# A change to a kernel

A Trainium2 kernel in raw Bass. Each change is traced through the code before it is run; then its result is given, and at the end why.

## The inputs

From the reference program:

~~~python
D_MODEL = 1024
BATCH = 1
SEQ = 512
DEPTH = 2
CHUNK = 64
N_A_LAYERS = DEPTH // 2
N_B_LAYERS = DEPTH - N_A_LAYERS
GMLP_BLOCK = 128
GMLP_WIDTH = D_MODEL
GMLP_GROUPS = 8
GMLP_GROUP_DIM = GMLP_WIDTH // GMLP_GROUPS
ATTN_HEADS = 16
HEAD_DIM = D_MODEL // ATTN_HEADS
LEFT_CHUNKS = 8
BAND_CHUNKS = LEFT_CHUNKS + 1
BAND = BAND_CHUNKS * CHUNK
REL_CLIP = 256
FFN_HIDDEN = 4 * D_MODEL
RMS_EPS = 1e-6
LN_EPS = 1e-5
NEG_INF = -1e30
DEPTH_2 = 1
Q_BLOCK = 128
ROPE_THETA = 10000.0
EPS = 1e-6
GN_EPS = 1e-5
NEG_BIG = -1e30
A_HEADS = 8
A_HEAD_DIM = 64
IDX_HEADS = 8
IDX_DIM = 64
TOPK_MAX = 256
A_WIDTH = A_HEADS * A_HEAD_DIM
R_HEADS = 4
R_QK_DIM = 128
R_V_DIM = 256
R_WIDTH = R_HEADS * R_V_DIM
D_FF = 2816
PLE_DIM = 256
IN_WIDTH = sum(IN_SPLITS)
_drawn_inputs = setup_inputs
def setup_inputs(seed=0):
    out = dict(first_inputs(seed))
    for name, value in second_inputs(seed + 1).items():
        if name != "x":
            out[name + "_2"] = value
    return out
def setup_inputs(seed=0):
    import zlib
    import numpy as np
    out = dict(_drawn_inputs(seed))
    spreads = {}
    factors = {'a_ln_b': 6.324,
     'ffn1_norm_2': 8.0,
     'mix_norm_2': 4.918,
     'ret_gn_2': 8.0,
     'ffn2_norm_2': 8.0,
     'ple_norm_2': 64.0,
     'p_2': 3.166,
     'w_ple_gate_2': 4.689,
     'w_ple_proj_2': 3.167}
    for name, (base, spread) in spreads.items():
        noise = np.random.default_rng([zlib.crc32(name.encode()), seed]).standard_normal(out[name].shape)
        drawn = base * np.exp(spread * noise) if base else spread * noise
        out[name] = __import__('jax').numpy.asarray(drawn.astype(out[name].dtype))
    for name, factor in factors.items():
        out[name] = (out[name] * factor).astype(out[name].dtype)
    return out
~~~

## The kernel

This version passes the check below. Parts that the changes do not touch are left out, as marked.

~~~python
from contextlib import ExitStack, contextmanager
import concourse.bass as bass
from concourse import mybir
F32 = mybir.dt.float32
F32R = mybir.dt.float32r
I32 = mybir.dt.int32
ALU = mybir.AluOpType
ACT = mybir.ActivationFunctionType
AX = mybir.AxisListType.X
P = 128
SEQ = 512
D = 1024
DT = D // P
TT = SEQ // P
# ... lines 15 to 17 left out
HD = 64
# ... lines 19 to 39 left out
FIRST = {name: sum(n for _, n in PRODUCTS[:k]) for k, (name, _) in enumerate(PRODUCTS)}
UNITS = sum(n for _, n in PRODUCTS)
def weight_plan():
    full = UNIT
    last = groups_of(FFN_B)[-1] * P
# ... lines 45 to 50 left out
    assert sum(n * len(c) for n, c in plan) == UNITS
    return plan
def unit_widths():
    return [w for times, widths in weight_plan() for _ in range(times) for w in widths]
POOL_RANGES = ((256, 295),)
AHEAD = 8
# ... lines 57 to 62 stand in the diff
            return (u - zero) % (2 * SLOTS)
    out = FIRST["mix_out"]
    if u >= out:
# ... lines 66 to 85 left out
def loop(eng, times, counts):
    counts = [(c, per) for c, per in counts if per]
    starts = [c.n for c, _ in counts]
# ... lines 89 to 96 left out
def program(nc, xT, weights, gains, cols, bs, wsT, rel, pos, ident_d, decay, pT, out):
    with ExitStack() as ctx:
        def at(name, kb, shape, dt=F32):
            return nc.alloc_sbuf_tensor_at(name, shape, dt, offset=16512 + int(kb * 1024))
        H = at("H", 0, [P, DT, SEQ])
        M = at("M", 16, [P, DT, SEQ])
        VT = at("VT", 16, [P, TT, D])
# ... lines 104 to 115 left out
        AQIQ = at("AQIQ", 64, [P, 8, SEQ])
        AK = at("AK", 80, [P, SEQ])
        IK = at("IK", 82, [P, SEQ])
        AVW = at("AVW", 84, [P, TT, P])
        SC = at("SC", 86, [P, 1280])
        MK = at("MK", 91, [P, 1280])
# ... lines 122 to 137 left out
        WLX = [at(f"WLX{n}", kb, [P, UNIT], F32R) for n, kb in enumerate((188, 92, 192, 196))]
        R1 = at("R1", 144, [P, DT, SEQ])
        BIAS = at("BIAS", 144, [P, 4, SEQ])
        KQ = at("KQ", 152, [P, 4, SEQ])
# ... lines 142 to 151 left out
        YAL = at("YAL", 168, [P, 4, SEQ], F32R)
        T = at("T", 176, [P, 4, SEQ])
        SS = at("SS", 184, [P, SEQ])
# ... lines 155 to 163 stand in the diff
        ONES = at("ONES", 202.5, [P, P])
        GAIN = at("GAIN", 203, [P, 15 * DT])
        COL = at("COL", 203.5, [P, 3 * DT])
# ... lines 167 to 170 left out
        MV = at("MV", 204.25, [P, TT, 2])
        SD = at("SD", 204.3125, [P, 4])
        RSD = at("RSD", 204.375, [P, 4])
        HALVES = (slice(0, SEQ // 2), slice(SEQ // 2, SEQ))
        COS64, SIN64, COS128, SIN128 = (ROT[:, n, :] for n in range(4))
        PS = ctx.enter_context(nc.psum_tensor("PS", [P, 8, SEQ], F32))
        def sem(name):
            return ctx.enter_context(nc.semaphore(name))
# ... lines 179 to 202 left out
        to_act, act_out = sem("to_act"), sem("act_out")
# ... lines 204 to 206 left out
        s_done2, x_done, e_done = sem("pair_scores_done"), sem("pair_biased"), sem("pair_exp_done")
        p_done, t_done2, pt_done = sem("pair_probs_ready"), sem("pair_transposed"), sem("pair_probs_t_ready")
        pv_done2, o_high, o_low = sem("pair_values_done"), sem("pair_high_ready"), sem("pair_low_ready")
# ... lines 210 to 218 left out
        sums_inverted, first_scaled = sem("sparse_sums_inverted"), sem("sparse_first_scaled")
        ya_high, ya_low = sem("sparse_high_ready"), sem("sparse_low_ready")
# ... lines 221 to 242 left out
        def n_of(t):
            return P * (t + 1)
        def off(t):
            return P * (t * (t + 1) // 2)
# ... lines 247 to 255 left out
        def pool_splits(u):
            return u >= UNITS or any(first <= u < end for first, end in POOL_RANGES)
        block = ctx.enter_context(nc.Block())
        @block.sync
        def _(sp):
            split = Count(weights_split)
            u = column = 0
            for times, widths in weight_plan():
                per = sum(widths)
                def body(i):
                    c = column
                    for s, w in enumerate(widths):
# ... lines 268 to 285 left out
        @block.gpsimd
        def _(pool):
# ... lines 288 to 306 left out
            for first, end in POOL_RANGES:
# ... lines 308 to 310 left out
                while u < end:
                    same = 1
                    while u + same * SLOTS + SLOTS <= end and \
# ... lines 314 to 321 left out
                    else:
                        n = min(SLOTS, end - u)
                        split_units(u, n)
                        u += n
        @block.tensor
        def _(pe):
# ... lines 328 to 332 left out
            def product(tiles, xh, xl, ready=None, after=None):
# ... lines 334 to 339 left out
                for k in range(tiles):
                    if ready is not None:
                        pe.wait_ge(ready.sem, ready.now(back=tiles - 1 - k))
                    w = slice(k * P, k * P + P)
# ... lines 344 to 353 left out
            def together(*units, before_last=None, high=None):
                first = split.n - SLOTS
                deepest = max(tiles for tiles, *_ in units)
                for k in range(deepest):
                    if k == deepest - 1 and before_last:
                        before_last()
                    if high:
                        pe.wait_ge(xh_ready, high(k))
                        w = slice(k * P, k * P + P)
                        for s, (tiles, xh, xl, ready) in enumerate(units):
# ... lines 364 to 366 left out
                            for n, part in enumerate(weights_of(first + s)):
# ... lines 368 to 370 left out
                        for s, (tiles, xh, xl, ready) in enumerate(units):
# ... lines 372 to 376 left out
                    for s, (tiles, xh, xl, ready) in enumerate(units):
# ... lines 378 to 383 left out
                        if all(ready is not before for *_, before in units[:s]):
# ... lines 385 to 417 left out
            def token_major_half(ready=None, before_last=None, high_now=None):
                first = split.n
                for q in range(4):
# ... lines 421 to 424 left out
                    for kk in range(2):
# ... lines 426 to 431 left out
                        for passes in ((XH, high), (XH, low)), ((XL, high),):
                            if ready is not None and passes[0][0] is XL:
                                pe.wait_ge(ready.sem, ready.now(back=DT - 1 - k))
                            for j in range(TT):
                                tok = slice(j * P, j * P + P)
# ... lines 437 to 455 left out
            def spread(bank_):
                pe.wait_ge(ri_ready, ri.next())
                for j in range(TT):
                    last = nc.tensor.matmul(PS[:, bank_, j * P:j * P + P],
                                            RT[:, TT + j:TT + j + 1].to_broadcast([P, P]), IDENT[:],
# ... lines 461 to 481 left out
            def stat_and_spread(src):
# ... lines 483 to 485 left out
                for j in range(TT):
                    last = nc.tensor.matmul(PS[:, 4 + j // 2, j % 2 * P:j % 2 * P + P],
                                            RT[:, TT + j:TT + j + 1].to_broadcast([P, P]), IDENT[:],
# ... lines 489 to 510 left out
            def first_half():
                for k in range(DT):
                    q, w = k // 2, slice(k % 2 * SEQ, k % 2 * SEQ + SEQ)
# ... lines 514 to 529 left out
            def second_half():
                for q in range(4):
# ... lines 532 to 534 left out
                    for j in range(TT):
                        if q == 0 and j == 2:
                            pe.wait_ge(root_ready, 1)
                        for kk in range(2):
                            k = 2 * q + kk
                            w = slice(kk * SEQ, kk * SEQ + SEQ)
# ... lines 541 to 545 left out
            def gate_unit(f):
# ... lines 547 to 551 left out
                for k in range(DT):
                    last = three_passes(u % SLOTS, u, slice(k * P, k * P + P), XH, XL, k, k == DT - 1)
# ... lines 554 to 562 left out
            def spatial(g):
# ... lines 564 to 568 left out
                for n in range(TT):
                    last = nc.tensor.matmul(PS[:, 4 + g % 4, n * P:n * P + P], VT[:, n, g * P:g * P + P],
                                            WST[:, g, :], start=True, stop=True)
                last.then_inc(gate_done, 1)
            def out_pass(u, k):
# ... lines 574 to 576 left out
                w = slice(k * P, k * P + P)
# ... lines 578 to 618 left out
            def kq_tile(j):
# ... lines 620 to 625 left out
                last = three_passes(kq_bank(n), n, slice(k * P, k * P + P), xh, xl, k, k == DT - 1)
# ... lines 627 to 630 left out
            def out_high(n, k):
                w = slice(k * P, k * P + P)
# ... lines 633 to 635 left out
            def out_low(n, k):
                w = slice(k * P, k * P + P)
                return nc.tensor.matmul(PS[:, out_bank(n), :].rearrange("p (t n) -> p t n", t=TT),
                                        weights_of(n)[0][:, w], OL[:, :, w], start=False, stop=(k == DT - 1))
            def out_tile(j):
                n, k = (out0 + j % 2, j // 2) if j < 2 * DT - 2 else (out0 + 2, j - 2 * DT + 2)
                if k == 0:
                    pe.wait_ge(weights_split, n + 1 + SLOTS)
                    pe.wait_ge(evacuated, n + 1 if n != out0 + 1 else out0 + SLOTS)
                    if n == out0 + 2:
                        pe.wait_ge(o_low, DT - 1)
                pe.wait_ge(o_low, k + 1)
                out_high(n, k)
                out_low(n, k)
            def filler(j):
                if j < 2 * DT * DT:
# ... lines 652 to 702 stand in the diff
            pe.wait_ge(o_low, DT)
            for n in range(out0, out0 + 3):
                out_low(n, DT - 1).then_inc(units_done, 1)
# ... lines 706 to 728 left out
            def transpose_avw():
                pe.wait_ge(evacuated, avw + 1 + SLOTS)
                for j in range(TT):
                    last = nc.tensor.transpose(PS[:, 7, j * P:j * P + P], T[:, 2, j * P:j * P + P], IDENT[:])
                last.then_inc(avw_done, 1)
            def index_pair(m):
                t, a = divmod(m, PAIRS)
# ... lines 736 to 741 left out
                for hh in range(2):
                    r = slice(hh * HD, hh * HD + HD)
                    nc.tensor.matmul(PS[:, 4 + m % 2 * 2 + hh, 0:n_of(t)], AQIQ[r, 4 + a, t * P:t * P + P],
                                     IK[r, 0:n_of(t)], start=True, stop=True).then_inc(index_done, 1)
            def beside_heads(j):
                if j == 3:
                    transpose_avw()
                if j % 2 == 1 and 0 <= j // 2 - 1 < TT * PAIRS:
# ... lines 750 to 757 left out
            def two_bank_tile(u, k, evacuations):
# ... lines 759 to 761 left out
                last = three_passes(2 + u % 2, u, slice(k * P, k * P + P), XH, XL, k, k == DT - 1)
# ... lines 763 to 767 left out
            def ret_scores(h):
# ... lines 769 to 773 left out
                for k in range(TT):
                    at_ = 256 if k == 3 else 0
                    nc.tensor.matmul(PS[:, 4 + min(k, 2), at_:at_ + SEQ - k * P], R1[:, 2 * h + 1, k * P:k * P + P],
                                     R1[:, 2 * h, k * P:SEQ], start=True, stop=True).then_inc(ret_s, 1)
            def ret_values(h):
# ... lines 779 to 782 left out
                for t in range(TT):
                    pe.wait_ge(ret_p, TT * h + t + 1)
                    for k in range(t + 1):
                        last = nc.tensor.matmul(PS[:, t // 2, t % 2 * 256:t % 2 * 256 + 256],
                                                T[:, k, (t - k) * P:(t - k + 1) * P],
                                                VT[:, k, h * 256:h * 256 + 256], start=(k == 0), stop=(k == t))
                    last.then_inc(ret_y, 1)
            def ret_transposes(h):
                for c in range(2):
                    for t in range(TT):
                        if c == 0:
                            pe.wait_ge(ret_n, TT * h + t + 1)
                        last = nc.tensor.transpose(PS[:, ret_bank(c), t * P:t * P + P],
                                                   YN[:, t, c * P:c * P + P], IDENT[:])
                    last.then_inc(ret_t, 1)
            ret_scores(0)
            for h in range(4):
                ret_gate(2 * h)
                ret_values(h)
                ret_gate(2 * h + 1)
# ... lines 803 to 858 stand in the diff
                pe.wait_ge(evacuated, bank.next())
                for k in range(DT):
                    w = slice(k * P, k * P + P)
# ... lines 862 to 869 left out
            ya = Count(ya_low, 4)
# ... lines 871 to 889 left out
        @block.scalar
        def _(act):
# ... lines 892 to 894 left out
            ta, me = Count(to_act), Count(act_self)
            sp_ = Count(spread_ready)
            act.dma_start(GAIN[:], gains).then_inc(in_gain, 16)
            for dst, src in ((COL, cols), (IDENT, ident_d)):
# ... lines 899 to 901 left out
            def split_high(u, turn=0):
# ... lines 903 to 907 left out
                act.wait_ge(landed[slot], turn * 16 + 16 * (u // SLOTS + 1))
# ... lines 909 to 923 left out
            def pre_norm(gs, free, ready, evacuates=None, halves=False):
                act.wait_ge(units_done, free + SLOTS)
                for t in range(DT):
# ... lines 927 to 930 left out
                    for n, (g, dst) in enumerate(gs):
                        part = HALVES[1] if t == 0 and halves else slice(0, SEQ)
# ... lines 933 to 956 left out
            def ffn(first, tiles, gated, tables=False):
# ... lines 958 to 960 left out
                def plain_units(u, n, turn):
                    for s in range(n):
# ... lines 963 to 967 left out
                        split_high(u + s + AHEAD, turn)
                def gated_units(u, n, turn):
                    for s in range(n):
                        act.wait_ge(evacuated, ev.next())
                        S.activation(T[:, 1, :], T[:, 0, :], ACT.Silu).then_inc(act_out, 1)
                        split_high(u + 2 * s + AHEAD, turn)
                        ev.next()
                        act.wait_ge(to_act, ta.next())
                        passed()
                        S.activation(HH[:, s, :], T[:, 2, :], ACT.Copy).then_inc(act_out, 1)
                        split_high(u + 2 * s + 1 + AHEAD, turn)
                def down_units(u, turn, tables=False):
                    for s in range(DT):
                        act.wait_ge(evacuated, ev.next())
                        if tables and s < 4:
                            act.wait_ge(to_act, ta.next())
                            S.activation(ROT[:, (1, 0, 3, 2)[s], :], ANG[:, 0, :], ACT.Sin).then_inc(act_out, 1)
                        split_high(u + s + AHEAD, turn)
# ... lines 986 to 995 left out
            S.activation(RECX[:, 0:1], GAIN[:, 0:1], ACT.Copy)
# ... lines 997 to 1005 left out
            def gelu_values(half):
                act.wait_ge(units_done, (half + 1) * SLOTS + SLOTS)
                for j in range(TT):
                    S.activation(VT[:, j, half * SEQ:half * SEQ + SEQ], PS[:, half * 4 + j, :],
                                 ACT.Gelu_apprx_tanh, scale=RT[:, TT + j:TT + j + 1]).then_inc(evacuated, 1)
            def gated_high(g):
                act.wait_ge(to_act, 3 + g)
# ... lines 1013 to 1025 left out
            act.wait_ge(to_act, ta.next())
            S.activation(SD[:], MV[:, :, 1], ACT.Sqrt, bias=col(C_EPS5)).then_inc(act_out, 1)
            split_high(12)
            split_high(13)
            act.wait_ge(to_act, ta.next())
            for j in range(TT):
                S.activation(VT[:, j, :], VT[:, j, :], ACT.Identity, bias=NMX[:, j:j + 1],
                             scale=RSD[:, j:j + 1]).then_inc(v_normed, 1)
# ... lines 1034 to 1066 left out
            def load_bias(p):
                h = slice(2 * p, 2 * p + 2)
                to = slice(p % 2 * 2, p % 2 * 2 + 2)
                act.dma_start(BIAS[CH:P, to, :], rel[CH:P, h, :]).then_inc(in_bias[p % 2], 16)
                act.dma_start(BIAS[0:CH, to, 0:SEQ - CH], rel[0:CH, h, 0:SEQ - CH]).then_inc(in_bias[p % 2], 16)
# ... lines 1072 to 1083 stand in the diff
                if v is not None:
                    act.wait_ge(units_done, min(v - SLOTS + 1, FIRST["att_out"]) + SLOTS)
                    split_high(v)
            act.wait_ge(units_done, FIRST["att_kq"] + SLOTS)
# ... lines 1088 to 1108 stand in the diff
            branch_squares(FIRST["att_out"], m=M2)
            branch_root()
            split_high(FIRST["ffn_a1"] - 1 + AHEAD)
# ... lines 1112 to 1135 left out
            def relus(first, last):
                for n in range(first, last):
# ... lines 1138 to 1141 left out
                    S.activation(RELU[:, n % 4, 0:n_of(t)], PS[:, 4 + n % 4, 0:n_of(t)], ACT.Relu)\
                     .then_inc(relu_done, 1)
            relus(0, 12)
            for t in range(TT):
                swap_halves(5 + t, heads + 6 + t, 32)
                act.wait_ge(scores_masked, t + 1)
                if t:
                    c = slice(off(t), off(t) + n_of(t))
                    S.activation(MK[:, c], SC[:, c], ACT.Copy).then_inc(work_copied, 1)
# ... lines 1151 to 1160 left out
            for h in range(4):
                ret_silu(2 * h)
                act.wait_ge(ret_mv, h + 1)
                S.activation(SD[:], MV[:, :, 1], ACT.Sqrt, bias=col(C_EPS5)).then_inc(ret_sd, 1)
# ... lines 1165 to 1168 left out
                    S.activation(RH[:, f, :], PS[:, ret_bank(c), :], ACT.Copy, scale=gain(G_RET, f))\
                     .then_inc(ret_high, 1)
            first_step, last_step = DT * TT, DT * TT + PAIRS * TT
# ... lines 1172 to 1205 stand in the diff
            for f in range(DT):
                u = FIRST["merge"] + 3 * f
                S.activation(merge_gate(f), merge_gate(f), ACT.Sigmoid).then_inc(ga_ready, 1)
# ... lines 1209 to 1242 left out
            for t in range(DT):
                act.wait_ge(to_act, ta.next())
                act.dma_start(out[:, t, :], R2[:, t, :]).then_inc(out_written, 16)
            act.wait_ge(out_written, 16 * DT)
        @block.vector
        def _(dve):
# ... lines 1249 to 1264 left out
            def split_low(u, turn=0):
# ... lines 1266 to 1270 left out
                dve.wait_ge(high_split, turn * SLOTS + u + 1)
# ... lines 1272 to 1310 left out
            def post_and_pre(g_out, gs, m, end):
                branch_rinv()
                for n, half in enumerate(HALVES):
# ... lines 1314 to 1318 left out
                for t in range(1, DT + 1):
# ... lines 1320 to 1333 left out
                    if t == 1:
                        split_low(end - 1 + AHEAD)
            def branch(u, added, m=M, shift=0):
                for t in range(DT):
                    src = unit(shift)
                    for n, part in enumerate(HALVES if t == DT - 1 else (slice(0, SEQ),)):
# ... lines 1340 to 1351 left out
            def ffn(first, tiles, gated, tail, tables=False):
# ... lines 1353 to 1358 left out
                def plain_units(u, n, turn):
                    for s in range(n):
# ... lines 1361 to 1364 left out
                        split_low(u + s + AHEAD, turn)
                def gated_units(u, n, turn):
                    for s in range(n):
                        src = unit()
                        V.tensor_tensor(T[:, 0, :], src, RI[:], ALU.mult).then_inc(evacuated, 1)
                        split_low(u + 2 * s + AHEAD, turn)
# ... lines 1371 to 1374 left out
                        V.tensor_tensor(T[:, 2, :], T[:, 3, :], T[:, 1, :], ALU.mult).then_inc(to_act, 1)
                        low(s, 2)
                        split_low(u + 2 * s + 1 + AHEAD, turn)
                def down_units(u, turn, added, tables=False):
                    for s in range(DT):
# ... lines 1380 to 1386 left out
                        split_low(u + s + AHEAD, turn)
# ... lines 1388 to 1397 left out
            def rotation_tables(step):
# ... lines 1399 to 1419 left out
                if step < 4:
                    V.tensor_scalar(a, a, PI_DOWN, -PI_DOWN, ALU.min, ALU.max).then_inc(to_act, 1)
# ... lines 1422 to 1446 left out
            def value_stats(half):
                for j in range(TT):
                    dve.wait_ge(evacuated, half * TT + j + 1 + SLOTS)
                    V.bn_stats(BN[:, j, half, :], VT[:, j, half * SEQ:half * SEQ + SEQ]).then_inc(dve_self, 1)
# ... lines 1451 to 1457 left out
            for j in range(TT):
                dve.wait_ge(dve_self, me.now(back=TT - 1 - j))
                last = V.bn_aggr(MV[:, j, :], BN[:, j, :, :])
# ... lines 1461 to 1467 stand in the diff
            def gate_bias():
                dve.wait_ge(rows_done, 1)
# ... lines 1470 to 1472 left out
            def gate(g):
# ... lines 1474 to 1476 left out
                if g >= 2:
                    dve.wait_ge(to_act, 2 + g - 1)
# ... lines 1479 to 1485 left out
                V.tensor_tensor(R1[:, g, :], t, R1[:, g, :], ALU.mult).then_inc(to_act, 1)
# ... lines 1487 to 1519 left out
            def token_major(half, to):
                first = done.n
                dve.wait_ge(units_done, done.next(4))
                for j in range(TT):
                    V.tensor_scalar(VT[:, j, half * SEQ:half * SEQ + SEQ], PS[:, (first + j) % SLOTS, :],
                                    RT[:, 4 + j:5 + j], None, ALU.mult).then_inc(evacuated, 1)
            token_major(0, VT)
# ... lines 1527 to 1531 left out
            token_major(1, VT)
            link(V.memset(BIAS[0:CH, :, SEQ - CH:SEQ], NEG))
            kq0, out0 = FIRST["att_kq"], FIRST["att_out"]
            def take_k(p):
                dve.wait_ge(units_done, done.next())
                V.tensor_tensor(KQ[:, p % 2, :], PS[:, kq_bank(kq0 + 2 * p), :], RI[:], ALU.mult).then_inc(evacuated, 1)
            def take_q(p):
                dve.wait_ge(units_done, done.next())
                V.scalar_tensor_tensor(KQ[:, 2 + p % 2, :], PS[:, kq_bank(kq0 + 2 * p + 1), :], HD ** -0.5, RI[:], ALU.mult, ALU.mult)\
                 .then_inc(evacuated, 1)
            def low_output(p):
                dve.wait_ge(o_high, p + 1)
                t = slice(p * P, p * P + P)
                V.tensor_tensor(OL[:, :, t], PS[:, p % 2, :].rearrange("p (t n) -> p t n", t=TT),
                                OH[:, p, :].rearrange("p (t n) -> p t n", t=TT).bitcast(F32), ALU.subtract)\
                 .then_inc(o_low, 1)
# ... lines 1548 to 1574 stand in the diff
                if ahead_of(s) is not None:
                    split_low(ahead_of(s))
            low_output(DT - 1)
# ... lines 1578 to 1601 left out
            cosine_part(0, COS64, HD ** -0.5)
            for n in range(4):
                cosine_part(n + 1, COS64, HD ** -0.5 if n < 3 else 1.0)
                sine_part(n, AQIQ[:, 4 + n, :], SIN64, HD ** -0.5)
# ... lines 1606 to 1612 left out
            link(V.tensor_copy(AVW[:].rearrange("p t n -> p (t n)"), PS[:, 7, :]))
            V.tensor_scalar(AVW[:, :, HD:HD + 8], AVW[:, :, HD:HD + 8], 8 ** -0.5, None, ALU.mult)\
             .then_inc(index_ready, 1)
            dve.wait_ge(index_ready, 1)
            def index_adds(t, first, last):
                s = SC[:, off(t):off(t) + n_of(t)]
                for h in range(first, last):
                    n = 8 * t + h
                    w = AVW[:, t, HD + h:HD + h + 1]
                    dve.wait_ge(relu_done, n + 1)
                    if h == 0:
                        V.tensor_scalar(s, RELU[:, n % 4, 0:n_of(t)], w, None, ALU.mult).then_inc(index_added, 1)
                    else:
                        dve.wait_ge(index_added, n)
                        V.scalar_tensor_tensor(s, RELU[:, n % 4, 0:n_of(t)], w, s, ALU.mult, ALU.add)\
                         .then_inc(index_added, 1)
                if last == 8:
                    dve.wait_ge(index_added, 8 * t + 8)
                    V.memset(s[0:CH, n_of(t) - CH:n_of(t)], NEG).then_inc(scores_masked, 1)
            def take(first, rounds):
                for r in range(first, first + rounds):
# ... lines 1634 to 1636 left out
                    work = MK[:, off(t):off(t) + n_of(t)]
# ... lines 1638 to 1640 left out
            for t in range(TT):
                cosine_part(5 + t, COS64, HD ** -0.5)
# ... lines 1643 to 1646 left out
                sine_part(5 + t, AQIQ[:, t, :], SIN64, HD ** -0.5)
# ... lines 1648 to 1651 left out
            sine_part(9, AK[:], SIN64, 1.0)
# ... lines 1653 to 1658 left out
            token_major(0, VT)
            take(32, 9)
            token_major(1, VT)
            def mask(t):
                c = slice(off(t), off(t) + n_of(t))
                ok = SC[:, c]
                link(V.tensor_scalar(ok, ok, 0.5 * NEG, None, ALU.is_gt))
                if t:
                    link(V.scalar_tensor_tensor(ok, MK[:, c], 0.5 * TAKEN, ok, ALU.is_lt, ALU.mult))
                V.tensor_scalar(MK[:, c], ok, -NEG, NEG, ALU.mult, ALU.add).then_inc(dve_self, 1)
# ... lines 1669 to 1671 left out
            def ret_decay(h):
                for k in range(TT):
                    n, at_ = SEQ - k * P, 256 if k == 3 else 0
                    dve.wait_ge(ret_s, TT * h + (k + 1 if k < 2 else TT))
                    V.tensor_tensor(T[:, k, 0:n], PS[:, 4 + min(k, 2), at_:at_ + n], DECAY[:, h, 0:n],
# ... lines 1677 to 1681 left out
            def ret_norm(h):
# ... lines 1683 to 1688 left out
                for t in range(TT):
                    dve.wait_ge(dve_self, me.now(back=TT - 1 - t))
                    last = V.bn_aggr(MV[:, t, :], BN[:, t, 0, :])
                last.then_inc(ret_mv, 1)
                dve.wait_ge(ret_sd, h + 1)
                link(V.reciprocal(RSD[:], SD[:]))
                for t in range(TT):
                    V.tensor_scalar(YN[:, t, :], y[t], MV[:, t, 0:1], RSD[:, t:t + 1],
# ... lines 1697 to 1724 left out
            first_step, last_step = DT * TT, DT * TT + PAIRS * TT
            def sparse_low(p):
                dve.wait_ge(ya_high, p + 1)
# ... lines 1728 to 1754 stand in the diff
            split_low(ga0 + DT - 1 + SLOTS)
            for f in range(DT):
                u = FIRST["merge"] + 3 * f
# ... lines 1758 to 1787 left out
            for t in range(DT):
# ... lines 1789 to 1793 left out
                for n, part in enumerate(HALVES if t == DT - 1 else (slice(0, SEQ),)):
# ... lines 1795 to 1802 left out
            for t in range(DT):
                V.scalar_tensor_tensor(R2[:, t, :], H[:, t, :], gain(G_B_FINAL, t), PS[:, 5, :], ALU.mult, ALU.mult)\
                 .then_inc(to_act, 1)
# ... lines 1806 to 1831 left out
        first = 0
# ... lines 1833 to 1851 left out
    w, at = [], 0
# ... lines 1853 to 1919 left out
~~~

## The check

Each version is built for the chip and then run in the instruction-level simulator with its race detector on. The run must end, and the outputs must be finite and agree with the reference within bounds. A version can fail by a data race, a semaphore race, a deadlock, NaN or inf, wrong values, a read of memory that it has not written, or a refusal by the build. The simulator fills memory that was never written with NaN and refuses most reads of bytes that still belong to an earlier tile.

## Change 1, to the kernel above

~~~diff
--- before.py
+++ after.py
@@ -57,6 +57,23 @@
 WIDE = ((0, 96, 0), (116, 256, 112))
 SPARE = (28, 124, 188, 331)
 PAIRS = 4
+BLOCKS = ((3,), (2, 0), (1,))
+TILE_OF = tuple(t for block in BLOCKS for t in block)
+START_OF = tuple(sum(t + 1 for t in block[:n]) for block in BLOCKS for n in range(len(block)))
+BLOCK_OF = tuple(b for b, block in enumerate(BLOCKS) for _ in block)
+def block_steps(b):
+    p, i = divmod(b, len(BLOCKS))
+    first = p * len(TILE_OF) + sum(len(block) for block in BLOCKS[:i])
+    return range(first, first + len(BLOCKS[i]))
+def block_of(s):
+    return s // len(TILE_OF) * len(BLOCKS) + BLOCK_OF[s % len(TILE_OF)]
+def place_of(s):
+    t, start = TILE_OF[s % len(TILE_OF)], START_OF[s % len(TILE_OF)]
+    return t, slice(start * P, (start + t + 1) * P)
+def block_width(b):
+    return P * sum(t + 1 for t in BLOCKS[b % len(BLOCKS)])
+def column_of(s, hh):
+    return block_of(s) % 2 * 4 + (s - block_steps(block_of(s))[0]) * 2 + hh
 def weight_slot(u):
     for first, end, zero in WIDE:
         if first <= u < end:
@@ -155,9 +172,9 @@
         RI = at("RI", 186, [P, SEQ])
         PROB = at("PROB", 188, [P, 2, 2, SEQ])
         PROBT = at("PROBT", 196, [P, 2, SEQ])
-        NMX = at("NMX", 203.875, [P, 4])
-        SUMX = at("SUMX", 203.90625, [P, 4])
-        RECX = at("RECX", 203.9375, [P, 4])
+        NMX = at("NMX", 203.875, [P, 8])
+        SUMX = at("SUMX", 203.90625, [P, 8])
+        RECX = at("RECX", 203.9375, [P, 8])
         ROT = at("ROT", 188, [P, 4, SEQ])
         POS = at("POS", 200, [P, SEQ], I32)
         IDENT = at("IDENT", 202, [P, P])
@@ -652,51 +669,59 @@
                     kq_tile(j)
                 elif j < 2 * DT * DT + 3 * (DT - 1):
                     out_tile(j - 2 * DT * DT)
-            def pair_scores(s):
-                p, t = divmod(s, TT)
-                if t == 0:
+            def pair_scores(b):
+                p = b // len(BLOCKS)
+                first = block_steps(b)[0]
+                if b % len(BLOCKS) == 0:
                     pe.wait_ge(evacuated, kq0 + 2 * p + 2 + SLOTS)
-                if s:
-                    pe.wait_ge(x_done, 2 * s)
+                if b:
+                    pe.wait_ge(x_done, 2 * first)
+                for s in block_steps(b):
+                    t, place = place_of(s)
+                    for hh in range(2):
+                        r = slice(hh * HD, hh * HD + HD)
+                        nc.tensor.matmul(PS[:, 4 + hh, place], KQ[r, 2 + p % 2, t * P:t * P + P],
+                                         KQ[r, p % 2, 0:n_of(t)], start=True, stop=True).then_inc(s_done2, 1)
+            def pair_transposes(b):
+                end = block_steps(b)[-1] + 1
                 for hh in range(2):
-                    r = slice(hh * HD, hh * HD + HD)
-                    nc.tensor.matmul(PS[:, 4 + hh, 0:n_of(t)], KQ[r, 2 + p % 2, t * P:t * P + P],
-                                     KQ[r, p % 2, 0:n_of(t)], start=True, stop=True).then_inc(s_done2, 1)
-            def pair_transposes(s):
-                t = s % TT
-                for hh in range(2):
-                    pe.wait_ge(p_done, 2 * s + hh + 1)
-                    if s:
-                        pe.wait_ge(pt_done, 2 * s - 1 + hh)
+                    pe.wait_ge(p_done, 2 * end - 1 + hh)
+                    if b:
+                        pe.wait_ge(pt_done, 2 * b - 1 + hh)
+                    for k in range(block_width(b) // P):
+                        last = nc.tensor.transpose(PS[:, 6 + hh, k * P:k * P + P],
+                                                   PROB[:, b % 2, hh, k * P:k * P + P], IDENT[:])
+                    last.then_inc(t_done2, 1)
+            def pair_values(b):
+                p = b // len(BLOCKS)
+                pe.wait_ge(pt_done, 2 * b + 2)
+                if b % len(BLOCKS) == 0 and p >= 2:
+                    pe.wait_ge(o_low, p - 1)
+                for s in block_steps(b):
+                    t, place = place_of(s)
                     for k in range(t + 1):
-                        last = nc.tensor.transpose(PS[:, 6 + hh, k * P:k * P + P],
-                                                   PROB[:, s % 2, hh, k * P:k * P + P], IDENT[:])
-                    last.then_inc(t_done2, 1)
-            def pair_values(s):
-                p, t = divmod(s, TT)
-                pe.wait_ge(pt_done, 2 * s + 2)
-                if t == 0 and p >= 2:
-                    pe.wait_ge(o_low, p - 1)
-                for k in range(t + 1):
-                    for hh in range(2):
-                        last = nc.tensor.matmul(PS[hh * HD:hh * HD + HD, p % 2, t * P:t * P + P],
-                                                VT[:, k, (2 * p + hh) * HD:(2 * p + hh) * HD + HD],
-                                                PROBT[:, hh, k * P:k * P + P], start=(k == 0), stop=(k == t))
-                        if k == t:
-                            last.then_inc(pv_done2, 1)
-            steps = DT * TT
+                        for hh in range(2):
+                            at_ = place.start + k * P
+                            last = nc.tensor.matmul(PS[hh * HD:hh * HD + HD, p % 2, t * P:t * P + P],
+                                                    VT[:, k, (2 * p + hh) * HD:(2 * p + hh) * HD + HD],
+                                                    PROBT[:, hh, at_:at_ + P], start=(k == 0), stop=(k == t))
+                            if k == t:
+                                last.then_inc(pv_done2, 1)
+            blocks = DT * len(BLOCKS)
+            tiles_of_block = (6, 6, 4)
             for j in range(2 * DT + 2):
                 filler(j)
-            for s in range(steps + 1):
-                j = 2 * DT + 2 + 4 * s
-                if s < steps:
-                    pair_scores(s)
-                if s:
-                    pair_transposes(s - 1)
-                for n in range(4):
+            j = 2 * DT + 2
+            for b in range(blocks + 1):
+                if b < blocks:
+                    pair_scores(b)
+                if b:
+                    pair_transposes(b - 1)
+                for n in range(tiles_of_block[b % len(BLOCKS)]):
                     filler(j + n)
-                if s:
-                    pair_values(s - 1)
+                j += tiles_of_block[b % len(BLOCKS)]
+                if b:
+                    pair_values(b - 1)
             pe.wait_ge(o_high, DT)
             for n in range(out0, out0 + 3):
                 out_high(n, DT - 1)
@@ -803,56 +828,63 @@
                 if h < 3:
                     ret_scores(h + 1)
                 ret_transposes(h)
-            first_step, last_step = DT * TT, DT * TT + PAIRS * TT
-            def sparse_scores(s):
-                p, t = divmod(s - first_step, TT)
-                if s == first_step:
+            first_step = DT * TT
+            first_block, last_block = DT * len(BLOCKS), (DT + PAIRS) * len(BLOCKS)
+            def sparse_scores(b):
+                p = b // len(BLOCKS) - DT
+                if b == first_block:
                     pe.wait_ge(ret_p, 4 * TT)
-                pe.wait_ge(x_done, 2 * s)
-                for hh in range(2):
-                    r = slice(hh * HD, hh * HD + HD)
-                    nc.tensor.matmul(PS[:, 4 + hh, 0:n_of(t)], AQIQ[r, p, t * P:t * P + P],
-                                     AK[r, 0:n_of(t)], start=True, stop=True).then_inc(s_done2, 1)
-            def sparse_transposes(s):
-                t = (s - first_step) % TT
-                if s == first_step:
+                pe.wait_ge(x_done, 2 * block_steps(b)[0])
+                for s in block_steps(b):
+                    t, place = place_of(s)
+                    for hh in range(2):
+                        r = slice(hh * HD, hh * HD + HD)
+                        nc.tensor.matmul(PS[:, 4 + hh, place], AQIQ[r, p, t * P:t * P + P],
+                                         AK[r, 0:n_of(t)], start=True, stop=True).then_inc(s_done2, 1)
+            def sparse_transposes(b):
+                end = block_steps(b)[-1] + 1
+                if b == first_block:
                     pe.wait_ge(ret_low, DT)
                 for hh in range(2):
                     if hh == 0:
-                        pe.wait_ge(first_scaled, s - first_step + 1)
+                        pe.wait_ge(first_scaled, end - first_step)
                     else:
-                        pe.wait_ge(p_done, first_step + s + 1)
-                    pe.wait_ge(pt_done, 2 * s - 1 + hh)
+                        pe.wait_ge(p_done, first_step + end)
+                    pe.wait_ge(pt_done, 2 * b - 1 + hh)
+                    for k in range(block_width(b) // P):
+                        last = nc.tensor.transpose(PS[:, 6 + hh, k * P:k * P + P],
+                                                   PROB[:, b % 2, hh, k * P:k * P + P], IDENT[:])
+                    last.then_inc(t_done2, 1)
+            def sparse_values(b):
+                p = b // len(BLOCKS) - DT
+                pe.wait_ge(pt_done, 2 * b + 2)
+                if b % len(BLOCKS) == 0 and p >= 2:
+                    pe.wait_ge(ya_low, p - 1)
+                for s in block_steps(b):
+                    t, place = place_of(s)
                     for k in range(t + 1):
-                        last = nc.tensor.transpose(PS[:, 6 + hh, k * P:k * P + P],
-                                                   PROB[:, s % 2, hh, k * P:k * P + P], IDENT[:])
-                    last.then_inc(t_done2, 1)
-            def sparse_values(s):
-                p, t = divmod(s - first_step, TT)
-                pe.wait_ge(pt_done, 2 * s + 2)
-                if t == 0 and p >= 2:
-                    pe.wait_ge(ya_low, p - 1)
-                for k in range(t + 1):
-                    for hh in range(2):
-                        last = nc.tensor.matmul(PS[hh * HD:hh * HD + HD, p % 2, t * P:t * P + P],
-                                                AVW[:, k, 0:HD], PROBT[:, hh, k * P:k * P + P],
-                                                start=(k == 0), stop=(k == t))
-                        if k == t:
-                            last.then_inc(pv_done2, 1)
+                        for hh in range(2):
+                            at_ = place.start + k * P
+                            last = nc.tensor.matmul(PS[hh * HD:hh * HD + HD, p % 2, t * P:t * P + P],
+                                                    AVW[:, k, 0:HD], PROBT[:, hh, at_:at_ + P],
+                                                    start=(k == 0), stop=(k == t))
+                            if k == t:
+                                last.then_inc(pv_done2, 1)
             def gate_a_tile(j):
                 if j < DT * DT:
                     u = ga0 + j // DT
                     two_bank_tile(u, j % DT, u - 1)
-            for s in range(first_step, last_step + 1):
-                j = 4 * (s - first_step)
-                if s < last_step:
-                    sparse_scores(s)
-                if s > first_step:
-                    sparse_transposes(s - 1)
-                for n in range(4):
+            j = 0
+            for b in range(first_block, last_block + 1):
+                if b < last_block:
+                    sparse_scores(b)
+                if b > first_block:
+                    sparse_transposes(b - 1)
+                for n in range(tiles_of_block[b % len(BLOCKS)]):
                     gate_a_tile(j + n)
-                if s > first_step:
-                    sparse_values(s - 1)
+                j += tiles_of_block[b % len(BLOCKS)]
+                if b > first_block:
+                    sparse_values(b - 1)
             def branch_b_product():
                 u = split.n - SLOTS
                 pe.wait_ge(weights_split, split.next())
@@ -1072,12 +1104,12 @@
             def high_output(p):
                 act.wait_ge(pv_done2, 2 * TT * (p + 1))
                 S.activation(OH[:, p, :], PS[:, p % 2, :], ACT.Copy).then_inc(o_high, 1)
-            def probs_out(s):
-                n = n_of(s % TT)
+            def probs_out(b):
+                n, first = block_width(b), block_steps(b)[0]
                 for hh in range(2):
-                    act.wait_ge(t_done2, 2 * s + hh + 1)
-                    if s:
-                        act.wait_ge(pv_done2, 2 * s - 1 + hh)
+                    act.wait_ge(t_done2, 2 * b + hh + 1)
+                    if b:
+                        act.wait_ge(pv_done2, 2 * first - 1 + hh)
                     S.activation(PROBT[:, hh, 0:n], PS[:, 6 + hh, 0:n], ACT.Copy).then_inc(pt_done, 1)
             def split_ahead(s):
                 v = ahead_of(s)
@@ -1088,21 +1120,22 @@
             load_bias(0)
             load_bias(1)
             for s in range(DT * TT):
-                p, t = divmod(s, TT)
-                if t == 1 and p:
+                p, turn = divmod(s, TT)
+                b = block_of(s)
+                if turn == 1 and p:
                     high_output(p - 1)
-                if s:
-                    probs_out(s - 1)
+                if s and s == block_steps(b)[0]:
+                    probs_out(b - 1)
                 for hh in range(2):
-                    c = s % 2 * 2 + hh
+                    c = column_of(s, hh)
                     act.wait_ge(x_done, 2 * s + hh + 1)
-                    x = PROB[:, s % 2, hh, 0:n_of(t)]
+                    x = PROB[:, b % 2, hh, place_of(s)[1]]
                     S.activation(x, x, ACT.Exp, bias=NMX[:, c:c + 1], scale=-1.0,
                                  accum_out=SUMX[:, c:c + 1]).then_inc(e_done, 1)
-                if t == TT - 1 and p + 2 < DT:
+                if turn == TT - 1 and p + 2 < DT:
                     load_bias(p + 2)
                 split_ahead(s)
-            probs_out(DT * TT - 1)
+            probs_out(DT * len(BLOCKS) - 1)
             high_output(DT - 1)
             for v in (6, 7):
                 split_high(FIRST["att_out"] + v)
@@ -1172,34 +1205,35 @@
             def sparse_high(p):
                 act.wait_ge(pv_done2, 2 * (first_step + TT * (p + 1)))
                 S.activation(YAH[:, p, :], PS[:, p % 2, :], ACT.Copy).then_inc(ya_high, 1)
-            def sparse_probs_out(s):
-                n = n_of((s - first_step) % TT)
+            def sparse_probs_out(b):
+                n, first = block_width(b), block_steps(b)[0]
                 for hh in range(2):
-                    act.wait_ge(t_done2, 2 * s + hh + 1)
-                    act.wait_ge(pv_done2, 2 * s - 1 + hh)
+                    act.wait_ge(t_done2, 2 * b + hh + 1)
+                    act.wait_ge(pv_done2, 2 * first - 1 + hh)
                     S.activation(PROBT[:, hh, 0:n], PS[:, 6 + hh, 0:n], ACT.Copy).then_inc(pt_done, 1)
             def split_behind(m):
                 act.wait_ge(evacuated, ga0 + m + 1 + SLOTS)
                 split_high(ga0 + m + SLOTS)
             for s in range(first_step, last_step):
-                p, t = divmod(s - first_step, TT)
-                if t == 1 and p:
+                p, turn = divmod(s - first_step, TT)
+                b = block_of(s)
+                if turn == 1 and p:
                     sparse_high(p - 1)
-                if s > first_step:
-                    sparse_probs_out(s - 1)
+                if s > first_step and s == block_steps(b)[0]:
+                    sparse_probs_out(b - 1)
                 for hh in range(2):
-                    c = s % 2 * 2 + hh
+                    c = column_of(s, hh)
                     act.wait_ge(x_done, 2 * s + hh + 1)
-                    x = PROB[:, s % 2, hh, 0:n_of(t)]
+                    x = PROB[:, b % 2, hh, place_of(s)[1]]
                     S.activation(x, x, ACT.Exp, bias=NMX[:, c:c + 1], scale=-1.0,
                                  accum_out=SUMX[:, c:c + 1]).then_inc(e_done, 1)
                 act.wait_ge(sums_inverted, s - first_step + 1)
-                c = s % 2 * 2
-                x = PROB[:, s % 2, 0, 0:n_of(t)]
+                c = column_of(s, 0)
+                x = PROB[:, b % 2, 0, place_of(s)[1]]
                 S.activation(x, x, ACT.Copy, scale=RECX[:, c:c + 1]).then_inc(first_scaled, 1)
-                if t % 2 == 1 and s > first_step + 2:
+                if turn % 2 == 1 and s > first_step + 2:
                     split_behind((s - first_step - 3) // 2)
-            sparse_probs_out(last_step - 1)
+            sparse_probs_out(block_of(last_step - 1))
             sparse_high(PAIRS - 1)
             split_behind(DT - 1)
             ev.n = SLOTS + FIRST["merge"]
@@ -1461,7 +1495,7 @@
             last.then_inc(to_act, 1)
             dve.wait_ge(act_out, ao.next())
             link(V.reciprocal(RSD[:], SD[:]))
-            V.scalar_tensor_tensor(NMX[:], MV[:, :, 0], -1.0, RSD[:], ALU.mult, ALU.mult).then_inc(to_act, 1)
+            V.scalar_tensor_tensor(NMX[:, 0:TT], MV[:, :, 0], -1.0, RSD[:], ALU.mult, ALU.mult).then_inc(to_act, 1)
             sp_.next()
             dve.wait_ge(ri_copied, rc.next())
             done.n = FIRST["gmlp_u"] + SLOTS
@@ -1548,27 +1582,28 @@
             take_k(0)
             take_q(0)
             for s in range(DT * TT):
-                p, t = divmod(s, TT)
+                p, turn = divmod(s, TT)
+                b, (t, place) = block_of(s), place_of(s)
                 n = n_of(t)
-                if t == 0:
+                if turn == 0:
                     dve.wait_ge(in_bias[p % 2], 32 * (p // 2 + 1))
                 for hh in range(2):
-                    c = s % 2 * 2 + hh
-                    dve.wait_ge(s_done2, 2 * s + hh + 1)
-                    if s >= 2:
-                        dve.wait_ge(t_done2, 2 * s - 3 + hh)
-                    V.tensor_tensor_reduce(PROB[:, s % 2, hh, 0:n], PS[:, 4 + hh, 0:n],
+                    c = column_of(s, hh)
+                    dve.wait_ge(s_done2, 2 * block_steps(b)[-1] + hh + 1)
+                    if b >= 2:
+                        dve.wait_ge(t_done2, 2 * b - 3 + hh)
+                    V.tensor_tensor_reduce(PROB[:, b % 2, hh, place], PS[:, 4 + hh, place],
                                            BIAS[:, p % 2 * 2 + hh, SEQ - n:SEQ],
                                            -1.0, 3e38, ALU.add, ALU.min, NMX[:, c:c + 1]).then_inc(x_done, 1)
-                if t == 1 and p < DT - 1:
+                if turn == 1 and p < DT - 1:
                     take_k(p + 1)
-                if t == 3 and p < DT - 1:
+                if turn == 3 and p < DT - 1:
                     take_q(p + 1)
-                if t == 1 and p:
+                if turn == 1 and p:
                     low_output(p - 1)
                 for hh in range(2):
-                    c = s % 2 * 2 + hh
-                    x = PROB[:, s % 2, hh, 0:n]
+                    c = column_of(s, hh)
+                    x = PROB[:, b % 2, hh, place]
                     dve.wait_ge(e_done, 2 * s + hh + 1)
                     link(V.reciprocal(RECX[:, c:c + 1], SUMX[:, c:c + 1]))
                     V.tensor_scalar(x, x, RECX[:, c:c + 1], None, ALU.mult).then_inc(p_done, 1)
@@ -1728,27 +1763,28 @@
                 V.tensor_tensor(YAL[:, p, :], PS[:, p % 2, :], YAH[:, p, :].bitcast(F32), ALU.subtract)\
                  .then_inc(ya_low, 1)
             for s in range(first_step, last_step):
-                p, t = divmod(s - first_step, TT)
+                p, turn = divmod(s - first_step, TT)
+                b, (t, place) = block_of(s), place_of(s)
                 n = n_of(t)
                 for hh in range(2):
-                    c = s % 2 * 2 + hh
-                    dve.wait_ge(s_done2, 2 * s + hh + 1)
-                    dve.wait_ge(t_done2, 2 * s - 3 + hh)
-                    V.tensor_tensor_reduce(PROB[:, s % 2, hh, 0:n], PS[:, 4 + hh, 0:n], MK[:, off(t):off(t) + n],
+                    c = column_of(s, hh)
+                    dve.wait_ge(s_done2, 2 * block_steps(b)[-1] + hh + 1)
+                    dve.wait_ge(t_done2, 2 * b - 3 + hh)
+                    V.tensor_tensor_reduce(PROB[:, b % 2, hh, place], PS[:, 4 + hh, place], MK[:, off(t):off(t) + n],
                                            -1.0, 3e38, ALU.add, ALU.min, NMX[:, c:c + 1]).then_inc(x_done, 1)
-                if t % 2 == 0 and s > first_step:
+                if turn % 2 == 0 and s > first_step:
                     m = (s - first_step - 2) // 2
                     two_bank_unit(ga0 + m, merge_gate(m))
-                if t == 1 and p:
+                if turn == 1 and p:
                     sparse_low(p - 1)
-                c = s % 2 * 2
+                c = column_of(s, 0)
                 dve.wait_ge(e_done, 2 * s + 1)
                 V.reciprocal(RECX[:, c:c + 1], SUMX[:, c:c + 1]).then_inc(sums_inverted, 1)
                 dve.wait_ge(e_done, 2 * s + 2)
-                x = PROB[:, s % 2, 1, 0:n]
+                x = PROB[:, b % 2, 1, place]
                 link(V.reciprocal(RECX[:, c + 1:c + 2], SUMX[:, c + 1:c + 2]))
                 V.tensor_scalar(x, x, RECX[:, c + 1:c + 2], None, ALU.mult).then_inc(p_done, 1)
-                if t % 2 == 1 and s > first_step + 2:
+                if turn % 2 == 1 and s > first_step + 2:
                     split_low(ga0 + (s - first_step - 3) // 2 + SLOTS)
             two_bank_unit(ga0 + DT - 1, merge_gate(DT - 1))
             sparse_low(PAIRS - 1)
~~~

### Trace

1. The diff, in order.
 - Constants: `BLOCKS = ((3,), (2, 0), (1,))` and helpers, giving steps a tile order and grouping them into blocks.
 - Tables: `NMX`, `SUMX`, `RECX` go from 4 to 8 columns at the same offsets.
 - PE pair phase: scores (banks 4, 5), transposes (banks 6, 7) and values (banks 0, 1) run per block. Semaphores `x_done`, `s_done2`, `p_done`, `pt_done`, `t_done2`, `pv_done2`. Fillers become 6, 6, 4.
 - PE sparse phase: the same, with `first_scaled`.
 - ACT pair and sparse: `probs_out(b)` per block; Exp on `PROB[:, b % 2, hh, place]`.
 - DVE: `NMX[:, 0:TT]` in the gMLP, and new waits and slices in both loops.

2. Helpers by hand. `TILE_OF` = (3,2,0,1), `START_OF` = (0,0,3,0), `BLOCK_OF` = (0,1,1,2). Steps 0..3 take columns 0:512, 0:384, 384:512, 0:256. `block_steps(0..3)` are 0; 1,2; 3; 4. Widths are 512, 512, 256, so each fits one 2 KiB bank and one 512-wide row of `PROB`. `block_of(47)` = 11*3+2 = 35, the last block of `last_block` = 36.

3. Small tables. 8 fp32 are 32 bytes = 0.03125 KiB. `NMX` ends at 203.90625 where `SUMX` starts, `SUMX` ends at 203.9375 where `RECX` starts, and `RECX` ends at 203.96875. The allocations of lines 167 to 170 are left out; the printed neighbours (`COL` at 203.5, `MV` at 204.25) stay clear. `column_of` gives 0,1 for block 0; 4..7 for block 1; 0,1 for block 2; 4,5 for block 3; 0..3 for block 4. The maximum is 7. `NMX[:, 0:TT]` keeps the gMLP operand shape equal to `MV[:, :, 0]`.

4. Could DVE read bank 4 while PE still writes the second tile of a block? PE issues (s1,h0), (s1,h1), (s2,h0), (s2,h1). After block 0, `s_done2` is 2, and these bring 3, 4, 5, 6. DVE waits for `2 * block_steps(b)[-1] + hh + 1`: 5 for bank 4, 6 for bank 5. At 5 both writes to bank 4 are complete and only bank 5 is being written. The suspicion closes there. The next block overwrites only after `x_done` >= `2 * first`, which counts both heads of every earlier step.

5. Does `start=True` on columns 384:512 destroy columns 0:384? The Trainium skill's PSUM page says that the flag clears written bits over the bank and not the data. Each score is one complete matmul, so nothing accumulates later into the first region. Row tiles: h0 uses rows 0-63 and always bank 4, h1 rows 64-127 and always bank 5; two row tiles never write one bank here.

6. `PROB` reuse. DVE at block b waits for `t_done2` >= `2 * b - 3 + hh`. `t_done2` now rises twice per block, so block b-2 head hh is number 2(b-2)+hh+1 = 2b-3+hh. Exact. Transposes wait for `p_done` >= 2*end-1+hh, the number of the block's last step at that head; all four 128-column pieces of block 1 are written by steps 1 and 2. No unwritten columns are read.

7. `PROBT` and banks 6, 7. PE waits for `pt_done` >= 2b-1+hh, the previous block's copy. ACT waits for `pv_done2` >= `2 * first - 1 + hh`; values still count two per step, so this is the last value matmul of head hh of the previous block. Values read `place.start + k*P`: tile 0 reads 384:512, matching its transpose. Output columns stay `t * P`, heads stay in separate quadrants, and each tile's group closes before the next `start`.

8. Deadlock through the filler. Before the loop 18 tiles are done; after iterations 3p, 3p+1, 3p+2 the totals are 16p+24, 16p+30, 16p+34. `take_k(p + 1)` at step 4p+1 needs 16p+24 tiles, before that step's `p_done`; iteration 3p+1 needs only `p_done` of step 4p and reaches 16p+30. `take_q(p + 1)` at step 4p+3 needs 16p+32; iteration 3p+2 reaches 16p+34. Both are met.

9. Can `split_ahead(s)` on ACT wait for a unit that PE can no longer reach? `ahead_of` is left out, so the reachable tile totals are compared. With ACT stopped at the end of turns 0..3, the old PE could reach 16p+26, +30, +34, +38. The new one reaches 16p+30, +30, +34, +40: never fewer. In the other direction, a unit starting at tile 16p+24 once sat in iteration 4p+1 and now sits in 3p+1, where ACT can finish steps 4p+1 and 4p+2. The unit at 16p+32 sat with step 4p+3 and still does. No splitting is demanded earlier.

10. Output tiles. Tiles 128, 129 fall in block 20; the second waits for all kq units evacuated, and `take_q(7)` at step 27 needs tile 127 and `scores(20)`, both issued earlier. Tiles 140, 141 (k = 6) fall in iteration 22 and need `o_low` 7. `low_output(6)` is at step 29, after `scores(22)`; `high_output(6)` needs `pv_done2` 56, from `values(20)` in iteration 21. Reachable. The totals are 18+128+6 = 152, against 149 filler tiles.

11. ACT order at step 4p+1: `high_output(p-1)` needs values of block 3p-1, issued in PE iteration 3p; their `probs_out(3p-1)` ran at step 4p. Then `probs_out(3p)` needs transposes of block 3p, in iteration 3p+1, which need `p_done` of step 4p only. No cycle. `load_bias(p + 2)` comes after ACT has waited for the last `x_done` of p, so the BIAS readers are finished.

12. Sparse phase, first block 24. `x_done` is 64 and `s_done2` 64 at its start. `t_done2` and `pt_done` are 48, which fits 2*24. The first transposes want `first_scaled` 1 and `p_done` 32+33 = 65, the first sparse increment. `sparse_probs_out(24)` wants `pv_done2` 63+hh, already met. Whether an omitted line still expects a total of 64 on `t_done2` or `pt_done` cannot be read; every printed consumer was converted.

13. Gate tiles. Totals after iterations are 16q+6, +12, +16. DVE turn 2 wants unit 2q (16q+8 tiles) and can get 16q+12; turn 0 wants unit 2q-1 (16q tiles) and iteration 3q-1 ends at 16q. The start of unit 2q+1 lies in iteration 3q+1. Even if it needed unit 2q evacuated, DVE step 4q+2 can run, as `scores(3q+1)` and `transposes(3q)` precede the fillers. The 70 calls cover 64 tiles.

14. First full-width writes of `PROB` at 188-196 come after `s_done2` from PE, whose matmuls complete in program order by the TensorE page. Earlier PE reads there, up to the scores, are ordered. `VT`, full `KQ`, `AVW` and `AK` are written whole before tile 3 comes first. The mask lines 1669 to 1671 are left out, but `mask(t)` runs within the retention code, ahead of the sparse loop on the same engine.

15. Weighing. No printed wait is off by a count, and no cycle or uncovered read appears. The riskiest access is the DVE read of a bank shared by two score tiles, closed by `dve.wait_ge(s_done2, 2 * block_steps(b)[-1] + hh + 1)`. The residual risk is an unseen consumer of the two recounted semaphores, or the unseen neighbour of `RECX`. The forecast is a pass.

Verdict before the run: it passes the check (chance of passing: 87 in 100).

### Result

The version passed the check. It also gave the right result on a Trainium2 chip.

## Why change 1 passed

A near version failed with a data race:

~~~text
PsumBankConflict: PSUM bank conflict (core 0): DVE READ(PS) and the earlier PE WRITE(PS) both use PSUM bank 4, partitions 0-31, and nothing orders them: the earlier instruction is PE instruction #2481 and engine DVE is only synchronized with PE instructions through #2479.
Prior Instruction I-3039 :  PE Matmult out=[dt.float32@PS_set+2432:[[4096, 128], [1, 128]]] in=[dt.float32@KQ_92_set:[[2048, 64], [1, 128]], dt.float32@KQ_92_set+1024:[[2048, 64], [1, 128]]] start_tensor_calc=True stop_tensor_calc=True tile_size=(64, 128) tile_position=(0, 0)  update:S[pair_scores_done]++1
[cut]
~~~

From that version to this one:

~~~diff
--- before.py
+++ after.py
@@ -1590,5 +1590,5 @@
                 for hh in range(2):
                     c = column_of(s, hh)
-                    dve.wait_ge(s_done2, 2 * s + hh + 1)
+                    dve.wait_ge(s_done2, 2 * block_steps(b)[-1] + hh + 1)
                     if b >= 2:
                         dve.wait_ge(t_done2, 2 * b - 3 + hh)
@@ -1769,5 +1769,5 @@
                 for hh in range(2):
                     c = column_of(s, hh)
-                    dve.wait_ge(s_done2, 2 * s + hh + 1)
+                    dve.wait_ge(s_done2, 2 * block_steps(b)[-1] + hh + 1)
                     dve.wait_ge(t_done2, 2 * b - 3 + hh)
                     V.tensor_tensor_reduce(PROB[:, b % 2, hh, place], PS[:, 4 + hh, place], MK[:, off(t):off(t) + n],
~~~

Block 1 puts tiles 2 and 0 side by side in one bank: columns 0:384 and 384:512 of bank 4 for head 0, and of bank 5 for head 1. PE raises `s_done2` to 3, 4, 5, 6 in the order (step 1, head 0), (step 1, head 1), (step 2, head 0), (step 2, head 1). `dve.wait_ge(s_done2, 2 * block_steps(b)[-1] + hh + 1)` waits for 5 and 6, so both writes to the bank being read are complete.

The near version waited `2 * s + hh + 1`, which is 3 for step 1, head 0. The message names the write left open: `PS_set+2432` is 4 * 512 + 384, the 128-column tile in bank 4, and its 64-row operand at position (0, 0) is head 0. DVE was ordered through PE #2479 only; the write is #2481, two matmuls later. The KQ operand places it in the pair phase. The sparse loop had the same wait; its failure there was not run.

The columns are disjoint, but the Trainium skill's PSUM page states that two engines collide by bank and 32-partition quadrant, at any address. Rule and message agree. In the other direction `pe.wait_ge(x_done, 2 * first)` keeps the next block's scores behind every DVE read.

The trace in hindsight. Step 4 decided it: it counted 3, 4, 5, 6 and closed the shared bank on 5 and 6, which is exactly what separates the two versions. Recounted, the filler totals 16p+24, +30, +34, the 152 filler calls against 149 tiles, the sparse starts 64 and 48, and the 70 gate calls all hold. 

Steps 3, 9, 12 and 14 rested partly on left-out lines: the neighbours of `RECX`, `ahead_of`, other users of `t_done2` and `pt_done`, and the mask's tail. The pass settles these for the simulator, and the chip run gave the right result. The trace did not test reuse of `NMX` and `SUMX` columns two blocks later; the `t_done2` wait, which follows `e_done` and `p_done` (for head 0 of the sparse phase, `first_scaled`), covers it.

To carry over. When several matmul results are packed into one PSUM bank and share a 32-partition quadrant, check that a reader on another engine waits for the last of those writes that is not itself kept behind the read, not only for the write of the columns it reads.
